# A change to a kernel

A Trainium2 kernel in Tile. Each change is traced through the code before it is run; then its result is given, and at the end why.

## The inputs

From the reference program:

~~~python
D_MODEL = 1024
BATCH = 1
SEQ = 512
DEPTH = 2
GRID_W = 64
CTX_LEN = 256
N_HEADS = 16
HEAD_DIM = D_MODEL // N_HEADS
NA_ROWS = 8
NA_COLS = 16
CONV_WIDTH = 3
FFN_HIDDEN = -(-8 * D_MODEL // (3 * 256)) * 256
EPS = 1e-6
NEG_INF = -1e30
kernel_name = "hybrid_conv_natten_prefix_dit"
_drawn_inputs = setup_inputs
def setup_inputs(seed: int = 0) -> dict:
    key = jax.random.key(seed)
    ks = jax.random.split(key, 18)
    D = D_MODEL
    n_conv = (DEPTH + 1) // 2
    n_attn = DEPTH // 2
    def nrm(k, shape):
        return jax.random.normal(k, shape, jnp.float32)
    def lin(k, shape, fan_in, gain=1.0):
        return nrm(k, shape) * (gain * fan_in ** -0.5)
    def norm_gain(k, shape):
        return 1.0 + 0.05 * nrm(k, shape)
    return {
        "x": nrm(ks[0], (BATCH, SEQ, D)),
        "c": nrm(ks[1], (BATCH, D)),
        "ctx": nrm(ks[2], (BATCH, CTX_LEN, D)),
        "c_ctx": nrm(ks[3], (D,)),
        "w_ada": lin(ks[4], (DEPTH, D, 6 * D), D, 0.5),
        "b_ada": 0.02 * nrm(ks[5], (DEPTH, 6 * D)),
        "norm_mix": norm_gain(ks[6], (DEPTH, D)),
        "norm_ffn": norm_gain(ks[7], (DEPTH, D)),
        "conv_w_in": lin(ks[8], (n_conv, D, 3 * D), D),
        "conv_w": lin(ks[9], (n_conv, CONV_WIDTH, D), CONV_WIDTH),
        "conv_w_out": lin(ks[10], (n_conv, D, D), D),
        "attn_w_qkv": lin(ks[11], (n_attn, D, 3 * D), D),
        "attn_q_norm": norm_gain(ks[12], (n_attn, HEAD_DIM)),
        "attn_k_norm": norm_gain(ks[13], (n_attn, HEAD_DIM)),
        "attn_rpb": 0.02 * nrm(ks[14], (n_attn, N_HEADS, 2 * NA_ROWS - 1, 2 * NA_COLS - 1)),
        "attn_w_out": lin(ks[15], (n_attn, D, D), D),
        "ffn_w_in": lin(ks[16], (DEPTH, D, 2 * FFN_HIDDEN), D),
        "ffn_w_out": lin(ks[17], (DEPTH, FFN_HIDDEN, D), FFN_HIDDEN),
    }
def setup_inputs(seed=0):
    import zlib
    import numpy as np
    out = dict(_drawn_inputs(seed))
    spreads = {}
    factors = {'ctx': 2.89, 'norm_ffn': 2.809, 'attn_q_norm': 8.0, 'attn_k_norm': 8.0, 'attn_rpb': 200.0}
    for name, (base, spread) in spreads.items():
        noise = np.random.default_rng([zlib.crc32(name.encode()), seed]).standard_normal(out[name].shape)
        drawn = base * np.exp(spread * noise) if base else spread * noise
        out[name] = __import__('jax').numpy.asarray(drawn.astype(out[name].dtype))
    for name, factor in factors.items():
        out[name] = (out[name] * factor).astype(out[name].dtype)
    return out
~~~

## The kernel

This version passes the check below. Parts that the changes do not touch are left out, as marked.

~~~python
from contextlib import ExitStack
import numpy as np
import concourse.bass as bass
import concourse.tile as tile
from concourse import mybir
from concourse._compat import with_exitstack
F32 = mybir.dt.float32
F32R = mybir.dt.float32r
AF = mybir.ActivationFunctionType
ALU = mybir.AluOpType
AX = mybir.AxisListType
P = 128
D = 1024
KT = D // P
NX = 512
NC = 256
NH = 16
HD = 64
HID = 2816
HT = HID // P
EPS = 1e-6
BIG = 1e30
V_BADA, V_NMIX, V_NFFN, V_CONV, V_C, V_CC, V_QN, V_KN = 0, 96, 112, 128, 152, 160, 168, 169
V_N = 170
C_ID, C_IND, C_SEL, C_MASK = 0, 128, 160, 288
MASK_AT = {0: (0, 192), 1: (192, 256), 2: (192, 256), 3: (448, 192)}
C_N = C_MASK + 640
@with_exitstack
def dit_kernel(
    ctx: ExitStack,
    tc: tile.TileContext,
    xT: bass.AP,
    ctxT: bass.AP,
    vec: bass.AP,
    cst: bass.AP,
    w_ada: bass.AP,
    conv_w_in: bass.AP,
    conv_w_out: bass.AP,
    attn_w_qkv: bass.AP,
    rpb: bass.AP,
    attn_w_out: bass.AP,
    ffn_w_in: bass.AP,
    ffn_w_out: bass.AP,
    outT: bass.AP,
):
    nc = tc.nc
    const = ctx.enter_context(tc.tile_pool(name="const", bufs=1))
    xr = ctx.enter_context(tc.tile_pool(name="xr", bufs=1))
    hx = ctx.enter_context(tc.tile_pool(name="hx", bufs=1))
    wp = ctx.enter_context(tc.tile_pool(name="wp", bufs=3))
    nrm = ctx.enter_context(tc.tile_pool(name="nrm", bufs=2))
# ... lines 52 to 55 left out
    ident = ct[:, C_ID:C_ID + P]
    ind = ct[:, C_IND:C_IND + 32]
    sel = const.tile([P, P], F32R, name="sel")
    nc.vector.tensor_copy(out=sel, in_=ct[:, C_SEL:C_SEL + P])
    ones = const.tile([P, 32], F32, name="ones")
    nc.vector.memset(ones, 1.0)
    ones2 = const.tile([P, 2, 32], F32, name="ones2")
    nc.vector.memset(ones2, 0.0)
    nc.vector.memset(ones2[:, 0, 0:1], 1.0)
    nc.vector.memset(ones2[:, 1, 1:2], 1.0)
    pick = const.tile([P, 4, P], F32, name="pick")
    nc.vector.memset(pick, 0.0)
    for j in range(4):
        nc.vector.memset(pick[32 * j:32 * j + 1, j, :], 1.0)
    cs = const.tile([P, KT, 32], F32, name="cs")
    nc.vector.memset(cs, 0.0)
    nc.scalar.activation(out=cs[:, :, 0], in_=vt[:, V_C:V_C + KT], func=AF.Silu)
    nc.scalar.activation(out=cs[:, :, 1], in_=vt[:, V_CC:V_CC + KT], func=AF.Silu)
    mod = [const.tile([P, 2, 48], F32, name=f"mod{i}") for i in range(2)]
    gains = {}
    x_t = [xr.tile([P, NX], F32, name=f"x{f}") for f in range(KT)]
    def split(wh, wl, src):
        nc.scalar.copy(out=wh, in_=src)
        nc.vector.tensor_tensor(out=wl, in0=src, in1=wh.bitcast(F32), op=ALU.subtract)
    class Stream:
        def __init__(self, items, ahead):
            self.items, self.ahead, self.i, self.done, self.blocks = items, ahead, 0, [], {}
        def _emit(self):
            key, half, src, nk = self.items[len(self.done)]
            if key not in self.blocks:
                raw = wp.tile([P, 2048], F32, name="raw", tag="raw")
                raw_v = raw[:, :nk * 256].rearrange("p (k c) -> p k c", k=nk)
                nc.sync.dma_start(out=raw_v, in_=src)
                self.blocks = {k: v for k, v in self.blocks.items() if k[0] == key[0]}
                self.blocks[key] = raw_v
            s = self.blocks[key][:, :, half * P:(half + 1) * P]
            wh = wp.tile([P, 8 * P], F32R, name="wh", tag="wh")
            wl = wp.tile([P, 8 * P], F32R, name="wl", tag="wl")
            wh_v = wh[:, :nk * P].rearrange("p (k c) -> p k c", k=nk)
            wl_v = wl[:, :nk * P].rearrange("p (k c) -> p k c", k=nk)
            split(wh_v, wl_v, s)
            self.done.append((wh_v, wl_v))
        def next(self):
            while len(self.done) < min(len(self.items), self.i + 1 + self.ahead):
                self._emit()
            w = self.done[self.i]
            self.done[self.i] = None
            self.i += 1
            return w
    def rows(w, r0, nk, c0):
        return w[r0:r0 + nk * P, c0:c0 + 256].rearrange("(k p) c -> p k c", p=P)
    def mm3(ps, w, hi, lo, nk):
        wh, wl = w
        for k in range(nk):
            nc.tensor.matmul(ps, wh[:, k, :], hi[k], start=(k == 0), stop=False)
            nc.tensor.matmul(ps, wh[:, k, :], lo[k], start=False, stop=False)
            nc.tensor.matmul(ps, wl[:, k, :], hi[k], start=False, stop=(k == nk - 1))
    def mm3s(outs, ws, hi, lo, nk):
        for k in range(nk):
            for ps, (wh, wl) in zip(outs, ws):
                nc.tensor.matmul(ps, wh[:, k, :], hi[k], start=(k == 0), stop=False)
                nc.tensor.matmul(ps, wh[:, k, :], lo[k], start=False, stop=False)
                nc.tensor.matmul(ps, wl[:, k, :], hi[k], start=False, stop=(k == nk - 1))
    class Ada:
# ... lines 120 to 126 stand in the diff
                nc.sync.dma_start(out=raw, in_=w_ada[0, k * P:(k + 1) * P, 0:2048])
                if k == 0:
                    self.ps = self.psum.tile([P, 512], F32, name="ada_ps", tag="ada", bufs=1)
                for j in range(4):
                    nc.tensor.matmul(
                        self.ps[32 * j:32 * j + 32, :], cs[:, k, :], raw[:, j * 512:(j + 1) * 512],
                        start=(k == 0), stop=(k == KT - 1))
                yield k
            self.finish(0, 0)
        def step(self, n=1):
            for _ in range(n):
                if self.pos < len(self.steps):
                    self._step(*self.steps[self.pos])
                    self.pos += 1
        def _step(self, i, q, half):
            raw = wp.tile([P, 2048], F32, name="raw", tag="raw")
            raw = raw.rearrange("p (k c) -> p k c", k=4)
            nc.sync.dma_start(out=raw, in_=w_ada[i, half * 512:(half + 1) * 512, q * 512:(q + 1) * 512].rearrange(
# ... lines 145 to 151 stand in the diff
                    w = cs[:, k, c:c + 1]
                    acc = self.acc[c]
                    if c == 0:
                        if k == 0:
                            nc.vector.tensor_scalar(out=acc, in0=raw[:, kk, :], scalar1=w, scalar2=None, op0=ALU.mult)
                        else:
                            nc.vector.scalar_tensor_tensor(out=acc, in0=raw[:, kk, :], scalar=w, in1=acc,
                                                           op0=ALU.mult, op1=ALU.add)
                    elif k == 0:
                        nc.scalar.activation(out=acc, in_=raw[:, kk, :], func=AF.Copy, scale=w)
                    else:
                        pr = self.pool.tile([P, 512], F32, name="pr", tag="pr", bufs=2)
                        nc.scalar.activation(out=pr, in_=raw[:, kk, :], func=AF.Copy, scale=w)
# ... lines 165 to 175 stand in the diff
        def finish(self, i, g):
            row = nrm.tile([P, 512], F32, name="row", tag="row", bufs=1)
            nc.vector.tensor_copy(out=row, in_=self.ps)
            tp = self.psum.tile([P, 512], F32, name="ada_tp", tag="ada", bufs=1)
            for s in range(4):
                nc.tensor.transpose(out=tp[:, s * P:(s + 1) * P], in_=row[:, s * P:(s + 1) * P], identity=ident)
            tv = tp.rearrange("p (s j m) -> p j s m", s=4, j=4)
            ba = vt[:, V_BADA + i * 48 + g * 16:V_BADA + i * 48 + g * 16 + 16].rearrange("p (j s) -> p j s", j=4)
            for cond in range(2 if i == 0 or g == 0 else 1):
                nc.vector.tensor_tensor(
                    out=mod[i][:, cond, g * 16:g * 16 + 16].rearrange("p (j s) -> p j s", j=4),
                    in0=tv[:, :, :, cond], in1=ba, op=ALU.add)
            if g == 1:
                return
            which = 0 if g == 0 else 1
            base = V_NMIX if which == 0 else V_NFFN
            at = 8 if which == 0 else 32
            gt = const.tile([P, 2, KT], F32, name=f"gain{i}{which}")
            for cond in range(2 if i == 0 or g == 0 else 1):
                nc.vector.scalar_tensor_tensor(
                    out=gt[:, cond, :], in0=mod[i][:, cond, at:at + KT], scalar=1.0,
                    in1=vt[:, base + i * KT:base + (i + 1) * KT], op0=ALU.add, op1=ALU.mult)
            gains[(i, which)] = gt
    def modv(i, cond, which, f):
        return mod[i][:, cond, which * 8 + f:which * 8 + f + 1]
    class Sum:
        def __init__(self, g, n):
            self.n = n
            self.a = nrm.tile([P, n], F32, name=f"acc{g}", tag=f"acc{g}", bufs=1)
            self.b = None
        def add(self, src, f, eng):
            if f == 0:
                nc.scalar.activation(out=self.a, in_=src, func=AF.Square)
                return
            sq = nrm.tile([P, NX], F32, name="sq", tag="sq")[:, :self.n]
            nc.scalar.activation(out=sq, in_=src, func=AF.Square)
            if f < KT - 1:
                eng.tensor_tensor(out=self.a, in0=self.a, in1=sq, op=ALU.add)
            else:
                self.b = sq
    def norm(psum, tag, src, acc, i, which, cond, n):
        ch = n // 4
        st = psum.tile([P, 512], F32, name="st", tag=tag)
        for j in range(4):
            for p, part in enumerate((acc.a, acc.b)):
                nc.tensor.matmul(st[32 * j:32 * j + 32, 0:ch], ones, part[:, j * ch:(j + 1) * ch],
                                 start=(p == 0), stop=(p == 1))
        v = nrm.tile([P, P], F32, name="v", tag="v", bufs=1)[:, :ch]
        y = nrm.tile([P, P], F32, name="y", tag="y", bufs=1)[:, :ch]
        nc.vector.tensor_scalar(out=v, in0=st[:, 0:ch], scalar1=1.0 / D, scalar2=EPS, op0=ALU.mult, op1=ALU.add)
        rsqrt(v, y)
        bc = psum.tile([P, 512], F32, name="bc", tag=tag)
        for j in range(4):
            nc.tensor.matmul(bc[:, j * ch:(j + 1) * ch], pick[:, j, :], y, start=True, stop=True)
        g = gains[(i, which)]
        his, los = [], []
        nm = "x" if cond == 0 else "c"
        for f in range(KT):
            t = nrm.tile([P, NX], F32, name="t", tag="t")[:, :n]
            hi = hx.tile([P, n], F32R, name=f"h{nm}h{f}", tag=f"h{nm}h{f}")
            lo = hx.tile([P, n], F32R, name=f"h{nm}l{f}", tag=f"h{nm}l{f}")
            sh = modv(i, cond, 3 * which, f)
            nc.vector.scalar_tensor_tensor(out=t, in0=src[f], scalar=g[:, cond, f:f + 1], in1=bc[:, :n],
                                           op0=ALU.mult, op1=ALU.mult)
            nc.scalar.activation(out=hi, in_=t, func=AF.Identity, bias=sh)
            nc.vector.scalar_tensor_tensor(out=lo, in0=t, scalar=sh, in1=hi.bitcast(F32),
                                           op0=ALU.add, op1=ALU.subtract)
            his.append(hi)
            los.append(lo)
        return his, los
# ... lines 246 to 251 stand in the diff
    def residual(psum, stream, i, gate, parts, nk, srcs, accs, tail, after_x=None):
        order = []
        for f in range(KT):
            order.append((f, 0))
            if len(parts) == 2 and f < KT - tail:
                order.append((f, 1))
        if len(parts) == 2:
            order += [(f, 1) for f in range(KT - tail, KT)]
        ws = {}
        for f, g in order:
            if f not in ws:
                ws[f] = stream.next()
            tiles, cond, n = parts[g]
            hi, lo = srcs[g]
            ps = psum.tile([P, 512], F32, name="ps", tag="mm")
            mm3(ps[:, :n], ws[f], hi, lo, nk)
            nc.vector.scalar_tensor_tensor(out=tiles[f], in0=ps[:, :n], scalar=modv(i, cond, gate, f),
                                           in1=tiles[f], op0=ALU.mult, op1=ALU.add)
            if accs is not None:
                accs[g].add(tiles[f], f, nc.gpsimd)
            if f == KT - 1 and g == 0 and after_x is not None:
                after_x()
    def new_accs(parts):
        return [Sum(g, n) for g, (_, _, n) in enumerate(parts)]
    class Normed:
        def __init__(self, psum, parts, accs, i, which):
            self.args = (psum, parts, accs, i, which)
            self.h = {}
        def __call__(self, g):
            if g not in self.h:
                psum, parts, accs, i, which = self.args
                t, cond, n = parts[g]
                self.h[g] = norm(psum, "mm", t, accs[g], i, which, cond, n)
            return self.h[g]
    def swiglu(psum, tmp, ap_, i, parts, hs, chunks, ada, accs=None, after_x=None):
        w_in, w_out = ffn_w_in[i], ffn_w_out[i]
        items, t0 = [], 0
        for ci, n_t in enumerate(chunks):
            for pr in range(n_t // 2):
                c = (t0 + 2 * pr) * P
                kg, ku = ((ci, pr), "g"), ((ci, pr), "u")
                for half in range(2):
                    items.append((kg, half, rows(w_in, 0, KT, c), KT))
                    items.append((ku, half, rows(w_in, 0, KT, HID + c), KT))
            for fp in range(KT // 2):
                for half in range(2):
                    items.append((((ci, "o", fp), ""), half, rows(w_out, t0 * P, n_t, fp * 256), n_t))
            t0 += n_t
        st = Stream(items, 1)
        for ci, n_t in enumerate(chunks):
            srcs = [([], []) for _ in parts]
            for tt in range(n_t):
                wg, wu = st.next(), st.next()
                for g, (tiles, cond, n) in enumerate(parts):
                    hi, lo = hs(g)
                    pg = psum.tile([P, 512], F32, name="ps", tag="mm")
                    pu = psum.tile([P, 512], F32, name="ps", tag="mm")
                    mm3s([pg[:, :n], pu[:, :n]], [wg, wu], hi, lo, KT)
                    sg = tmp.tile([P, NX], F32, name="sg", tag="ta")[:, :n]
                    nc.scalar.activation(out=sg, in_=pg[:, :n], func=AF.Silu)
                    nc.vector.tensor_tensor(out=sg, in0=pu[:, :n], in1=sg, op=ALU.mult)
                    ah = ap_.tile([P, n], F32R, name=f"ah{g}", tag=f"ah{g}")
                    al = ap_.tile([P, n], F32R, name=f"al{g}", tag=f"al{g}")
                    split(ah, al, sg)
                    srcs[g][0].append(ah)
                    srcs[g][1].append(al)
                if ada is not None:
                    ada.step()
            last = ci == len(chunks) - 1
            residual(psum, st, i, 5, parts, n_t, srcs, accs if last else None, 2, after_x if last else None)
    with ExitStack() as l0:
        cr = l0.enter_context(tc.tile_pool(name="cr", bufs=1))
        c_t = [cr.tile([P, NC], F32, name=f"c{f}") for f in range(KT)]
        tmp = l0.enter_context(tc.tile_pool(name="tmp0", bufs=2))
        ap0 = l0.enter_context(tc.tile_pool(name="ap0", bufs=8))
        psum = l0.enter_context(tc.tile_pool(name="ps0", bufs=7, space=bass.MemoryType.PSUM))
        ada = Ada(psum, tmp)
        parts = [(x_t, 0, NX), (c_t, 1, NC)]
        accs = new_accs(parts)
        for k in ada.first():
            if k == 2:
                for f in range(KT):
                    nc.sync.dma_start(out=x_t[f], in_=xT[f * P:(f + 1) * P, :])
        for f in range(KT):
            nc.scalar.dma_start(out=c_t[f], in_=ctxT[f * P:(f + 1) * P, :])
        for f in range(KT):
            accs[0].add(x_t[f], f, nc.vector)
        for f in range(KT):
            accs[1].add(c_t[f], f, nc.gpsimd)
        hs = Normed(psum, parts, accs, 0, 0)
        items = []
        w_in = conv_w_in[0]
        for pr in range(KT // 2):
            for half in range(2):
                for part in (1, 2, 0):
                    items.append(((pr, part), half, rows(w_in, 0, KT, part * D + pr * 256), KT))
        for pr in range(KT // 2):
            for half in range(2):
                items.append((("o", pr), half, rows(conv_w_out[0], 0, KT, pr * 256), KT))
# ... lines 351 to 353 left out
        for f in range(KT):
            wc, wu, wb = st.next(), st.next(), st.next()
            for g, (tiles, cond, n) in enumerate(parts):
                pad = 8 if g == 0 else 1
                hi, lo = hs(g)
                pc, pu, pb = [psum.tile([P, 512], F32, name="ps", tag="mm") for _ in range(3)]
                mm3s([pc[:, :n], pu[:, :n], pb[:, :n]], [wc, wu, wb], hi, lo, KT)
                cg = tmp.tile([P, NX], F32, name="cg", tag="ta")[:, :n]
                nc.scalar.copy(out=cg, in_=pc[:, :n])
                z = tmp.tile([P, NX + 16], F32, name="z", tag="tb")[:, :n + 2 * pad]
                nc.vector.tensor_tensor(out=z[:, pad:pad + n], in0=pu[:, :n], in1=cg, op=ALU.mult)
# ... lines 365 to 367 left out
                    nc.gpsimd.tensor_copy(out=z[:, 1:8], in_=z[:, pad + n - 8:pad + n - 1])
                    nc.gpsimd.tensor_copy(out=z[:, pad + n:pad + n + 7], in_=z[:, pad + 1:pad + 8])
                wv = [vt[:, V_CONV + j * KT + f:V_CONV + j * KT + f + 1] for j in range(3)]
                a = tmp.tile([P, NX], F32, name="a", tag="ta")[:, :n]
                nc.vector.tensor_scalar(out=a, in0=z[:, pad:pad + n], scalar1=wv[1], scalar2=None, op0=ALU.mult)
                nc.vector.scalar_tensor_tensor(out=a, in0=z[:, 0:n], scalar=wv[0], in1=a, op0=ALU.mult, op1=ALU.add)
                nc.vector.scalar_tensor_tensor(out=a, in0=z[:, 2 * pad:2 * pad + n], scalar=wv[2], in1=a,
                                               op0=ALU.mult, op1=ALU.add)
                nc.vector.tensor_tensor(out=a, in0=pb[:, :n], in1=a, op=ALU.mult)
                ah = ap0.tile([P, n], F32R, name=f"ah{g}", tag=f"ah{g}")
                al = ap0.tile([P, n], F32R, name=f"al{g}", tag=f"al{g}")
                split(ah, al, a)
                srcs[g][0].append(ah)
# ... lines 381 to 395 stand in the diff
        pa = l1.enter_context(tc.tile_pool(name="pa", bufs=2))
        po = l1.enter_context(tc.tile_pool(name="po", bufs=1))
        psum = l1.enter_context(tc.tile_pool(name="ps1", bufs=3, space=bass.MemoryType.PSUM))
        g8 = po.tile([P, 1], F32, name="g8")
        nc.vector.tensor_scalar(out=g8, in0=vt[:, V_QN:V_QN + 1], scalar1=-(HD ** -0.5), scalar2=None, op0=ALU.mult)
        kn = vt[:, V_KN:V_KN + 1]
        sqc = nrm.tile([P, NX], F32, name="sqc", tag="acc0", bufs=1)
        nc.vector.memset(sqc, 0.0)
        w = attn_w_qkv[0]
        items = []
        for pr in range(KT // 2):
            for half in range(2):
                for part in range(3):
                    items.append(((pr, part), half, rows(w, 0, KT, part * D + pr * 256), KT))
        for pr in range(KT // 2):
# ... lines 411 to 460 stand in the diff
            nk = NC + NX
            for a in range(2):
                own, oth = slice(64 * a, 64 * a + 64), slice(64 - 64 * a, 128 - 64 * a)
                nc.scalar.copy(out=qs[a][own], in_=q_sb[own])
                nc.vector.tensor_tensor(out=qs[a][oth], in0=q_sb[own], in1=qs[a][own].bitcast(F32), op=ALU.subtract)
# ... lines 466 to 540 stand in the diff
            split(h, l, o_t[f])
            oh.append(h)
            ol.append(l)
        accs = new_accs(parts)
        residual(psum, st, 1, 2, parts, KT, [(oh, ol)], accs, 0)
    with ExitStack() as l2:
        tmp = l2.enter_context(tc.tile_pool(name="tmp2", bufs=3))
        ap2 = l2.enter_context(tc.tile_pool(name="ap2", bufs=10))
        psum = l2.enter_context(tc.tile_pool(name="ps2", bufs=8, space=bass.MemoryType.PSUM))
        hs = Normed(psum, parts, accs, 1, 1)
        swiglu(psum, tmp, ap2, 1, parts, hs, (8, 8, 6), None)
        for f in range(KT):
            nc.scalar.dma_start(out=outT[f * P:(f + 1) * P, :], in_=x_t[f])
def _const_table():
# ... lines 555 to 562 left out
    for b, (m0, ln) in MASK_AT.items():
        kc = np.arange(ln) // 8 + max(0, 16 * b - 8)
        start = np.clip(qc + 16 * b - 8, 0, 48)[:, None]
        ok = (kc[None] >= start) & (kc[None] < start + 16)
        t[:, C_MASK + m0:C_MASK + m0 + ln] = np.where(ok, 0.0, BIG)
# ... lines 568 to 570 left out
def kernel(x, c, ctx, c_ctx, w_ada, b_ada, norm_mix, norm_ffn, conv_w_in, conv_w, conv_w_out,
# ... lines 572 to 576 left out
    xT = f(x)[0].reshape(8, 64, D).transpose(2, 1, 0).reshape(D, NX)
    vec = np.concatenate([
        _feat(f(b_ada)), _feat(f(norm_mix)), _feat(f(norm_ffn)), _feat(f(conv_w)), _feat(f(c)), _feat(f(c_ctx)),
        np.tile(f(attn_q_norm)[0], 2)[:, None], np.tile(f(attn_k_norm)[0], 2)[:, None]], axis=1)
# ... lines 581 to 588 left out
    arrays, args = {}, []
    for name, a in ins.items():
        a = np.ascontiguousarray(a)
        arrays[f"in_{name}_dram"] = a
        args.append(nc.dram_tensor(f"in_{name}_dram", a.shape, mybir.dt.from_np(a.dtype), kind="ExternalInput").ap())
    args.append(nc.dram_tensor("out_0_dram", (D, NX), F32, kind="ExternalOutput").ap())
    with _tile.TileContext(nc, schedule_with_timeline_sim=True) as tc:
        dit_kernel(tc, *args)
    r = _run(nc, [arrays], core_ids=[0])
    o = r.results[0]["out_0_dram"]
    return np.ascontiguousarray(o.reshape(D, 64, 8).transpose(2, 1, 0).reshape(1, NX, D))
~~~

## The check

Each version is built for the chip and then run in the instruction-level simulator with its race detector on. The run must end, and the outputs must be finite and agree with the reference within bounds. A version can fail by a data race, a semaphore race, a deadlock, NaN or inf, wrong values, a read of memory that it has not written, or a refusal by the build. The simulator fills memory that was never written with NaN and refuses most reads of bytes that still belong to an earlier tile. Tile gives a tile its slot at its first write; tiles of one tag take their slots in the order in which the code first writes them, while other ready work may be reordered; a deadlock over slots is found when the kernel is built.

## Change 1, to the kernel above

~~~diff
--- before.py
+++ after.py
@@ -120,7 +120,7 @@
         def __init__(self, psum, pool):
             self.psum, self.pool = psum, pool
             self.steps = [(i, q, half) for i in range(2) for q in range(4 if i == 0 else 0, 12) for half in range(2)]
-            self.pos = 0
+            self.pos, self.todo = 0, None
         def first(self):
             for k in range(KT):
                 raw = wp.tile([P, 2048], F32, name="raw", tag="raw")
@@ -145,7 +145,7 @@
                 "(k p) c -> p k c", p=P))
             both = i == 0 or q < 4
             if half == 0:
-                self.acc = [self.pool.tile([P, 512], F32, name=f"aa{c}", tag=f"aa{c}", bufs=1) for c in range(1 + both)]
+                self.acc = [self.pool.tile([P, 512], F32, name=f"aa{c}", tag=f"aa{c}", bufs=2) for c in range(1 + both)]
             for kk in range(4):
                 k = half * 4 + kk
                 for c in range(1 + both):
@@ -165,11 +165,18 @@
                         nc.gpsimd.tensor_tensor(out=acc, in0=acc, in1=pr, op=ALU.add)
             if half == 0:
                 return
+            self.flush()
+            self.todo = (i, q, both, self.acc)
+        def flush(self):
+            if self.todo is None:
+                return
+            i, q, both, accs = self.todo
+            self.todo = None
             j = q % 4
             if j == 0:
                 self.ps = self.psum.tile([P, 512], F32, name="ada_ps", tag="ada", bufs=1)
             for c in range(1 + both):
-                nc.tensor.matmul(self.ps[32 * j:32 * j + 32, :], ones2[:, c, :], self.acc[c],
+                nc.tensor.matmul(self.ps[32 * j:32 * j + 32, :], ones2[:, c, :], accs[c],
                                  start=(c == 0), stop=(c == both))
             if j == 3:
                 self.finish(i, q // 4)
@@ -246,6 +253,11 @@
     def rsqrt(v, y):
         nc.scalar.activation(out=y, in_=v, func=AF.Sqrt)
         nc.vector.reciprocal(out=y, in_=y)
+        newton(v, y)
+    def load_set(i):
+        nc.scalar.add_instruction(mybir.InstLoadActFuncSet(
+            name=nc.get_next_instruction_name(), engine=mybir.EngineType.Activation, act_func_set_id=i))
+    def newton(v, y):
         nc.vector.tensor_tensor(out=v, in0=v, in1=y, op=ALU.mult)
         nc.vector.scalar_tensor_tensor(out=v, in0=v, scalar=-0.5, in1=y, op0=ALU.mult, op1=ALU.mult)
         nc.vector.scalar_tensor_tensor(out=y, in0=v, scalar=1.5, in1=y, op0=ALU.add, op1=ALU.mult)
@@ -381,15 +393,15 @@
                 srcs[g][1].append(al)
             ada.step(2)
         accs = new_accs(parts)
+        ada.flush()
         hs = Normed(psum, parts, accs, 0, 1)
         residual(psum, st, 0, 2, parts, KT, srcs, accs, 2, lambda: hs(0))
         accs = new_accs(parts)
         hs1 = Normed(psum, parts, accs, 1, 0)
         def after():
-            ada.step(48)
+            ada.flush()
             hs1(0)
         swiglu(psum, tmp, ap0, 0, parts, hs, (6, 8, 8), ada, accs, after)
-        hs1(1)
     parts = [(x_t, 0, NX)]
     NK = NC + NX + 64
     with ExitStack() as l1:
@@ -411,50 +423,88 @@
             for half in range(2):
                 items.append(((("o", pr), ""), half, rows(attn_w_out[0], 0, KT, pr * 256), KT))
         st = Stream(items, 1)
-        (xh, xl), (ch, cl) = hs1(0), hs1(1)
+        load_set(6)
         o_t = [po.tile([P, NX], F32, name=f"o{f}") for f in range(KT)]
         def project(pr):
+            r = {}
             wq, wk, wv = st.next(), st.next(), st.next()
+            q_sb = pa.tile([P, NX], F32, name="q_sb", tag="q_sb", bufs=1)
+            k_sb = pa.tile([P, NC + NX], F32, name="k_sb", tag="k_sb", bufs=1)
+            v_sb = pa.tile([P, NC + NX], F32, name="v_sb", tag="v_sb", bufs=1)
+            r.update(q_sb=q_sb, k_sb=k_sb, v_sb=v_sb)
             bias = pa.tile([P, 2, 256], F32, name="bias", tag="bias", bufs=1)
             nc.scalar.dma_start(out=bias, in_=rpb[2 * pr:2 * pr + 2].rearrange("h q k -> q h k"))
+            xh, xl = hs1(0)
+            def take(ps, n, dst, gain, sq):
+                if sq is None:
+                    nc.scalar.copy(out=dst, in_=ps[:, :n])
+                    return
+                nc.scalar.activation(out=sq[:, :n], in_=ps[:, :n], func=AF.Square)
+                nc.scalar.activation(out=dst, in_=ps[:, :n], func=AF.Copy, scale=gain)
+            sq_q = nrm.tile([P, NX], F32, name="sq", tag="sq")
+            sq_k = nrm.tile([P, NX], F32, name="sq", tag="sq")
+            jobs = [(wq, NX, q_sb, g8, sq_q), (wk, NX, k_sb[:, NC:], kn, sq_k), (wv, NX, v_sb[:, NC:], None, None)]
+            if pr == 0:
+                pss = [psum.tile([P, 512], F32, name="ps", tag="mm") for _ in range(3)]
+                mm3s(pss, [wq, wk, wv], xh, xl, KT)
+                for ps, (_, n, dst, gain, sq) in zip(pss, jobs):
+                    take(ps, n, dst, gain, sq)
+                yield r
+            else:
+                for wt, n, dst, gain, sq in jobs:
+                    ps = psum.tile([P, 512], F32, name="ps", tag="mm")
+                    mm3(ps, wt, xh, xl, KT)
+                    take(ps, n, dst, gain, sq)
+                    yield r
+            ch, cl = hs1(1)
+            for wt, n, dst, gain, sq in ((wk, NC, k_sb[:, :NC], kn, sqc), (wv, NC, v_sb[:, :NC], None, None)):
+                ps = psum.tile([P, 512], F32, name="ps", tag="mm")
+                mm3(ps[:, :n], wt, ch, cl, KT)
+                take(ps, n, dst, gain, sq)
+                yield r
+            stt = psum.tile([P, 512], F32, name="stt", tag="mm")
+            for row, sq in ((0, sq_q), (32, sq_k), (64, sqc)):
+                nc.tensor.matmul(stt[row:row + 32, :], ind, sq, start=True, stop=True)
+            v = nrm.tile([P, 512], F32, name="rv", tag="row", bufs=1)[0:96]
+            nc.vector.tensor_scalar(out=v, in0=stt[0:96, :], scalar1=1.0 / HD, scalar2=EPS, op0=ALU.mult, op1=ALU.add)
+            r["v"] = v
             nb = pa.tile([P, 2, 640], F32, name="nb", tag="nb", bufs=1)
             for a in range(2):
                 for b, lo in ((0, 64), (1, 0), (3, 0)):
                     m0, ln = MASK_AT[b]
                     nc.gpsimd.tensor_tensor(out=nb[:, a, m0:m0 + ln], in0=ct[:, C_MASK + m0:C_MASK + m0 + ln],
                                             in1=bias[:, a, lo:lo + ln], op=ALU.subtract)
-            q_sb = pa.tile([P, NX], F32, name="q_sb", tag="q_sb", bufs=1)
-            k_sb = pa.tile([P, NC + NX], F32, name="k_sb", tag="k_sb", bufs=1)
-            v_sb = pa.tile([P, NC + NX], F32, name="v_sb", tag="v_sb", bufs=1)
-            stt = psum.tile([P, 512], F32, name="stt", tag="mm")
-            def one(wt, hi, lo, n, dst, gain, sq, row):
-                ps = psum.tile([P, 512], F32, name="ps", tag="mm")
-                mm3(ps[:, :n], wt, hi, lo, KT)
-                if sq is None:
-                    nc.scalar.copy(out=dst, in_=ps[:, :n])
-                    return
-                nc.scalar.activation(out=sq[:, :n], in_=ps[:, :n], func=AF.Square)
-                nc.scalar.activation(out=dst, in_=ps[:, :n], func=AF.Copy, scale=gain)
-                nc.tensor.matmul(stt[row:row + 32, :], ind, sq, start=True, stop=True)
-            sq_q = nrm.tile([P, NX], F32, name="sq", tag="sq")
-            sq_k = nrm.tile([P, NX], F32, name="sq", tag="sq")
-            one(wq, xh, xl, NX, q_sb, g8, sq_q, 0)
-            one(wk, xh, xl, NX, k_sb[:, NC:], kn, sq_k, 32)
-            one(wk, ch, cl, NC, k_sb[:, :NC], kn, sqc, 64)
-            one(wv, xh, xl, NX, v_sb[:, NC:], None, None, 0)
-            one(wv, ch, cl, NC, v_sb[:, :NC], None, None, 0)
-            v = nrm.tile([P, 512], F32, name="rv", tag="row", bufs=1)[0:96]
+            r["nb"] = nb
+        def operands(r):
+            q_sb, k_sb, v_sb, v = r["q_sb"], r["k_sb"], r["v_sb"], r["v"]
             y = nrm.tile([P, 512], F32, name="ry", tag="t")[0:96]
-            nc.vector.tensor_scalar(out=v, in0=stt[0:96, :], scalar1=1.0 / HD, scalar2=EPS, op0=ALU.mult, op1=ALU.add)
-            rsqrt(v, y)
+            nc.scalar.activation(out=y, in_=v, func=AF.Ln)
+            nc.scalar.activation(out=y, in_=y, func=AF.Exp, scale=-0.5)
+            newton(v, y)
             yh = nrm.tile([P, 512], F32R, name="yh", tag="row", bufs=1)[0:96]
             yl = nrm.tile([P, 512], F32R, name="yl", tag="t")[0:96]
             split(yh, yl, y)
+            vv = pa.tile([P, 6, P], F32, name="vv", tag="vv")
+            t1 = psum.tile([P, 512], F32, name="t1", tag="mm")
+            vx = v_sb[:, NC:]
+            edge = nrm.tile([P, P], F32, name="edge", tag="v", bufs=1)
+            nc.gpsimd.tensor_copy(out=edge[:, 0:64], in_=vx[:, 0:64])
+            nc.gpsimd.tensor_copy(out=edge[:, 64:128], in_=vx[:, NX - 64:NX])
+            for s in range(3):
+                nc.tensor.transpose(out=t1[:, s * P:(s + 1) * P], in_=vx[:, 64 + s * P:64 + (s + 1) * P], identity=ident)
+            nc.tensor.transpose(out=t1[:, 3 * P:4 * P], in_=edge, identity=ident)
+            nc.scalar.copy(out=vv[:, 0:4, :].rearrange("p a b -> p (a b)"), in_=t1)
+            t2 = psum.tile([P, 512], F32, name="t2", tag="mm")
+            for s in range(2):
+                nc.tensor.transpose(out=t2[:, s * P:(s + 1) * P], in_=v_sb[:, s * P:(s + 1) * P], identity=ident)
+            nc.vector.tensor_copy(out=vv[:, 4:6, :].rearrange("p a b -> p (a b)"), in_=t2[:, 0:2 * P])
+            yield
             for row, n, dst in ((0, NX, q_sb), (32, NX, k_sb[:, NC:]), (64, NC, k_sb[:, :NC])):
                 bc = psum.tile([P, 512], F32, name="bc", tag="mm")
                 nc.tensor.matmul(bc[:, :n], sel[row:row + 32, :], yh[row:row + 32, :n], start=True, stop=False)
                 nc.tensor.matmul(bc[:, :n], sel[row:row + 32, :], yl[row:row + 32, :n], start=False, stop=True)
                 nc.vector.tensor_tensor(out=dst, in0=dst, in1=bc[:, :n], op=ALU.mult)
+            yield
             qs = [pa.tile([P, NX], F32R, name=f"qs{a}", tag=f"qs{a}") for a in range(2)]
             kh = [pa.tile([P, NK], F32R, name=f"kh{a}", tag=f"kh{a}") for a in range(2)]
             kl = pa.tile([P, NK], F32R, name="kl", tag="kl")
@@ -466,75 +516,96 @@
                 nc.scalar.copy(out=kh[a][own, :nk], in_=k_sb[own])
                 nc.gpsimd.tensor_copy(out=kh[a][oth, :nk], in_=k_sb[own])
                 nc.vector.tensor_tensor(out=kl[own, :nk], in0=k_sb[own], in1=kh[a][own, :nk].bitcast(F32), op=ALU.subtract)
-                nc.vector.memset(kh[a][:, nk:].bitcast(F32), 0.0)
-            nc.vector.memset(kl[:, nk:].bitcast(F32), 0.0)
-            vv = pa.tile([P, 6, P], F32, name="vv", tag="vv")
-            t1 = psum.tile([P, 512], F32, name="t1", tag="mm")
-            t2 = psum.tile([P, 512], F32, name="t2", tag="mm")
-            vx = v_sb[:, NC:]
-            edge = nrm.tile([P, P], F32, name="edge", tag="v", bufs=1)
-            nc.gpsimd.tensor_copy(out=edge[:, 0:64], in_=vx[:, 0:64])
-            nc.gpsimd.tensor_copy(out=edge[:, 64:128], in_=vx[:, NX - 64:NX])
-            for s in range(3):
-                nc.tensor.transpose(out=t1[:, s * P:(s + 1) * P], in_=vx[:, 64 + s * P:64 + (s + 1) * P], identity=ident)
-            nc.tensor.transpose(out=t1[:, 3 * P:4 * P], in_=edge, identity=ident)
-            for s in range(2):
-                nc.tensor.transpose(out=t2[:, s * P:(s + 1) * P], in_=v_sb[:, s * P:(s + 1) * P], identity=ident)
-            nc.scalar.copy(out=vv[:, 0:4, :].rearrange("p a b -> p (a b)"), in_=t1)
-            nc.vector.tensor_copy(out=vv[:, 4:6, :].rearrange("p a b -> p (a b)"), in_=t2[:, 0:2 * P])
-            return qs, kh, kl, vv, nb
-        def attend(pr, ops):
-            qs, kh, kl, vv, nb = ops
-            for b in range(4):
-                op_ = psum.tile([P, 512], F32, name="op", tag="op", bufs=1)
-                w0 = NC + max(0, P * b - 64)
-                m0, ln = MASK_AT[b]
-                tot = NC + ln
-                for a in range(2):
-                    own = slice(64 * a, 64 * a + 64)
-                    s = psum.tile([P, 512], F32, name="s", tag="s", bufs=2)
-                    bs = slice(b * P, (b + 1) * P)
-                    def keys(t):
-                        return bass.AP(tensor=t.tensor, offset=t.offset, ap=[t.ap[0], [w0, 2], [1, 256]])
-                    nc.tensor.matmul(s, qs[a][:, bs], keys(kh[a]), start=True, stop=False)
-                    nc.tensor.matmul(s, qs[a][own, bs], keys(kl[own]), start=False, stop=True)
-                    mn = pa.tile([P, 4], F32, name="mn", tag="mn", bufs=4)
-                    nc.vector.tensor_reduce(out=mn[:, 0:1], in_=s[:, 0:NC], op=ALU.min, axis=AX.X)
-                    nc.vector.tensor_tensor_reduce(out=s[:, NC:tot], in0=s[:, NC:tot], in1=nb[:, a, m0:m0 + ln],
-                                                   scale=1.0, scalar=mn[:, 0:1], op0=ALU.add, op1=ALU.min,
-                                                   accum_out=mn[:, 1:2])
-                    pt = pa.tile([P, 512], F32, name="pt", tag="pt")
-                    nc.scalar.activation(out=pt[:, :tot], in_=s[:, :tot], func=AF.Exp, scale=-1.0, bias=mn[:, 1:2],
-                                         accum_out=mn[:, 2:3])
-                    nc.vector.reciprocal(out=mn[:, 3:4], in_=mn[:, 2:3])
-                    nc.vector.tensor_scalar(out=pt[:, :tot], in0=pt[:, :tot], scalar1=mn[:, 3:4], scalar2=None,
-                                            op0=ALU.mult)
-                    tp = psum.tile([P, 512], F32, name="tp", tag="tp", bufs=2)
-                    tps = pa.tile([P, 512], F32, name="tps", tag="tps")
-                    if b == 0:
-                        tl = [(0, 0, P, 4), (P, 0, P, 5), (NC, 0, 64, 3), (NC + 64, 0, P, 0)]
-                    elif b == 3:
-                        tl = [(0, 0, P, 4), (P, 0, P, 5), (NC, 0, P, 2), (NC + 64, 64, P, 3)]
-                    else:
-                        tl = [(0, 0, P, 4), (P, 0, P, 5), (NC, 0, P, b - 1), (NC + P, 0, P, b)]
-                    for j, (c0, p0, p1, vi) in enumerate(tl):
-                        nc.tensor.transpose(out=tp[0:p1, j * P:(j + 1) * P], in_=pt[:, c0:c0 + p1], identity=ident)
-                    if b == 0:
-                        nc.scalar.copy(out=tps[:, 0:2 * P], in_=tp[:, 0:2 * P])
-                        nc.scalar.copy(out=tps[0:64, 2 * P:3 * P], in_=tp[0:64, 2 * P:3 * P])
-                        nc.scalar.copy(out=tps[:, 3 * P:4 * P], in_=tp[:, 3 * P:4 * P])
-                    else:
-                        nc.scalar.copy(out=tps, in_=tp)
-                    for j, (c0, p0, p1, vi) in enumerate(tl):
-                        nc.tensor.matmul(op_[own, 0:P], vv[p0:p1, vi, own], tps[p0:p1, j * P:(j + 1) * P],
-                                         start=(j == 0), stop=(j == 3))
-                nc.vector.tensor_copy(out=o_t[pr][:, b * P:(b + 1) * P], in_=op_[:, 0:P])
-        ops = project(0)
+                nc.gpsimd.memset(kh[a][:, nk:].bitcast(F32), 0.0)
+            nc.gpsimd.memset(kl[:, nk:].bitcast(F32), 0.0)
+            r["ops"] = (qs, kh, kl, vv, r["nb"])
+        def keys(t, w0):
+            return bass.AP(tensor=t.tensor, offset=t.offset, ap=[t.ap[0], [w0, 2], [1, 256]])
+        def scores(r, b, a):
+            qs, kh, kl, vv, nb = r["ops"]
+            w0 = NC + max(0, P * b - 64)
+            m0, ln = MASK_AT[b]
+            tot = NC + ln
+            own = slice(64 * a, 64 * a + 64)
+            bs = slice(b * P, (b + 1) * P)
+            s = psum.tile([P, 512], F32, name="s", tag="s", bufs=2)
+            nc.tensor.matmul(s, qs[a][:, bs], keys(kh[a], w0), start=True, stop=False)
+            nc.tensor.matmul(s, qs[a][own, bs], keys(kl[own], w0), start=False, stop=True)
+            mn = pa.tile([P, 4], F32, name="mn", tag="mn", bufs=4)
+            nc.vector.tensor_reduce(out=mn[:, 0:1], in_=s[:, 0:NC], op=ALU.min, axis=AX.X)
+            nc.vector.tensor_tensor_reduce(out=s[:, NC:tot], in0=s[:, NC:tot], in1=nb[:, a, m0:m0 + ln],
+                                           scale=1.0, scalar=mn[:, 0:1], op0=ALU.add, op1=ALU.min,
+                                           accum_out=mn[:, 1:2])
+            pt = pa.tile([P, 512], F32, name="pt", tag="pt")
+            nc.scalar.activation(out=pt[:, :tot], in_=s[:, :tot], func=AF.Exp, scale=-1.0, bias=mn[:, 1:2],
+                                 accum_out=mn[:, 2:3])
+            nc.vector.reciprocal(out=mn[:, 3:4], in_=mn[:, 2:3])
+            nc.vector.tensor_scalar(out=pt[:, :tot], in0=pt[:, :tot], scalar1=mn[:, 3:4], scalar2=None, op0=ALU.mult)
+            return pt
+        def mean(r, b, a, pt, op_):
+            vv = r["ops"][3]
+            own = slice(64 * a, 64 * a + 64)
+            tp = psum.tile([P, 512], F32, name="tp", tag="tp", bufs=2)
+            tps = pa.tile([P, 512], F32, name="tps", tag="tps")
+            if b == 0:
+                tl = [(0, 0, P, 4), (P, 0, P, 5), (NC + 64, 0, P, 0), (NC, 0, 64, 3)]
+            elif b == 3:
+                tl = [(0, 0, P, 4), (P, 0, P, 5), (NC, 0, P, 2), (NC + 64, 64, P, 3)]
+            else:
+                tl = [(0, 0, P, 4), (P, 0, P, 5), (NC, 0, P, b - 1), (NC + P, 0, P, b)]
+            for j, (c0, p0, p1, vi) in enumerate(tl):
+                nc.tensor.transpose(out=tp[0:p1, j * P:(j + 1) * P], in_=pt[:, c0:c0 + p1], identity=ident)
+            if b == 0:
+                nc.scalar.copy(out=tps[:, 0:3 * P], in_=tp[:, 0:3 * P])
+                nc.scalar.copy(out=tps[0:64, 3 * P:4 * P], in_=tp[0:64, 3 * P:4 * P])
+            else:
+                nc.scalar.copy(out=tps, in_=tp)
+            for j, (c0, p0, p1, vi) in enumerate(tl):
+                nc.tensor.matmul(op_[own, 0:P], vv[p0:p1, vi, own], tps[p0:p1, j * P:(j + 1) * P],
+                                 start=(j == 0), stop=(j == 3))
+        def drain(gen):
+            out = None
+            for out in gen:
+                pass
+            return out
+        oh, ol = [], []
+        r = drain(project(0))
+        drain(operands(r))
+        nxt = drain(project(1))
         for pr in range(KT):
-            nxt = project(pr + 1) if pr + 1 < KT else None
-            attend(pr, ops)
-            ops = nxt
-        oh, ol = [], []
+            side = []
+            if pr + 1 < KT:
+                side.append(operands(nxt))
+            if pr + 2 < KT:
+                side.append(project(pr + 2))
+            cur, after = r, None
+            def fill():
+                nonlocal after
+                while side:
+                    try:
+                        v = next(side[0])
+                        if v is not None:
+                            after = v
+                        return
+                    except StopIteration:
+                        side.pop(0)
+            units = [(b, a) for b in range(4) for a in range(2)]
+            pts = {}
+            op_ = None
+            for u in range(len(units) + 1):
+                if u < len(units):
+                    pts[u] = scores(cur, *units[u])
+                if u > 0:
+                    b, a = units[u - 1]
+                    if a == 0:
+                        op_ = psum.tile([P, 512], F32, name="op", tag="op", bufs=1)
+                    mean(cur, b, a, pts.pop(u - 1), op_)
+                    if a == 1:
+                        nc.vector.tensor_copy(out=o_t[pr][:, b * P:(b + 1) * P], in_=op_[:, 0:P])
+                fill()
+            while side:
+                fill()
+            r, nxt = nxt, after
         for f in range(KT):
             h = hx.tile([P, NX], F32R, name=f"hxh{f}", tag=f"hxh{f}")
             l = hx.tile([P, NX], F32R, name=f"hxl{f}", tag=f"hxl{f}")
~~~

### Trace

1. Diff in order.
 - `Ada.__init__` adds `todo`. Tags `aa0`/`aa1` go from 1 to 2 slots.
 - `_step` ends in `flush()` plus `todo`; `flush` does the four-row PSUM matmuls into tag `ada` and calls `finish`.
 - `rsqrt` is split into `newton`; `load_set` emits an activation-table load.
 - In l0, `ada.flush()` comes before `Normed`; `after()` loses `ada.step(48)` and gets `ada.flush()`; the line `hs1(1)` goes.
 - In l1, `load_set(6)`; `project` and `operands` become generators using `pa`, `nrm` tags `sq`, `row`, `t`, `v`, and PSUM tag `mm` (3 slots).
 - `scores`/`mean` replace `attend`, with tags `s`, `tp`, `op`, `pt`, `tps`, `mn`; the b == 0 transposes are reordered; a new software pipeline drives them.

2. Accumulator slots. Can a new `aa` overwrite one waiting in `todo`? Quarter q allocates at half 0 while `todo` still holds quarter q-1: two live, two slots. At half 1 `self.flush()` reads q-1, then `self.todo = (i, q, both, self.acc)`. Quarter q+1 takes the slot of q-1, whose last reader was traced in that flush. `accs` in the tuple keeps the tile objects apart. Closed.

3. Does every quarter get flushed? `self.steps` holds, for i=0, q = 4..11 in two halves = 16 entries, and for i=1, q = 0..11 in two halves = 24 entries: 40 in all. The conv loop calls `ada.step(2)` for eight f: 16, exactly i=0. `ada.flush()` after the loop then handles q=11, j=3, so `finish(0, 2)` sets `gains[(0, 1)]` before `hs` needs it. That half holds.

4. For i=1 the printed steps are those in `swiglu`: `ada.step()` once per `tt`, over chunks (6, 8, 8) = 22 calls. Those are entries 0..21, q = 0..10 in both halves. q = 11 is entries 22 and 23. The old `after()` had `ada.step(48)`, which would consume any remainder; `_step` is bounded by `if self.pos < len(self.steps)`. The new `after()` has only `ada.flush()`, which flushes q=10 (j=2): the matmul for rows 64..95 happens, `if j == 3` is false, and `finish(1, 2)` is not called.

5. Who needs that group? `finish(i, 2)` sets which=1, writes `mod[1][:, 0, 32:48]` and stores `gains[(1, 1)]`. In l2, `hs = Normed(psum, parts, accs, 1, 1)` leads to `norm(..., 1, 1, ...)` and `g = gains[(i, which)]`. With no entry the lookup raises while the kernel is being built. The l2 `swiglu` passes `None` for `ada`, and no later `step` is printed. Lines 351 to 353 are left out and lie before the conv loop; two further step calls there would bring the count to 40. On the printed lines the count is 38.

6. The removed `hs1(1)`. It stood inside `with ExitStack() as l0`, so the context norm ran while `cr`, `ps0` and `tmp0` were open. `Normed.args` stores the l0 `psum`, and `parts` there includes `(c_t, 1, NC)`. `after()` calls only `hs1(0)`. The first call with g=1 is now `ch, cl = hs1(1)` in `project(0)`, under l1.

7. At that point what does `norm` touch? `psum.tile([P, 512], F32, name="st", tag=tag)` asks pool `ps0` for a tile, after its `with` has ended; `bc` likewise. `src[f]` is `c_t[f]`, from the ended pool `cr`. PSUM cannot hold both pools: `ps0` is 7 `mm` + 1 `ada` = 8 banks; `ps1` is 3 `mm` + 2 `s` + 2 `tp` + 1 `op` = 8 banks, and the Trainium skill on PSUM gives 8 banks per partition. Only the cached `hs1(0)` is safe. This is a second fault, whose exact manifestation (refused allocation, or a read of given-up bytes) the code does not settle.

8. Sum buffer in that norm: `accs[1].b` is a `sq` tile. `sq_q` and `sq_k` are first written before the late norm in code; `sq_k` needs the slot of that `b`, released after the `st` matmul, which does not depend on `sq_k`. No cycle from `sq` alone.

9. `nb` has one slot, and `project(1)` is drained before pair 0's scores. Does it deadlock? nb(1) waits for the eight scores of pair 0; those need nb(0), qs(0), kh(0), kl(0), all from earlier work. bias(2) waits on nb(1). Nothing in pair 0 waits on nb(1), so there is no cycle.

10. `q_sb`, `k_sb`, `v_sb` with one slot: `side` runs `operands(nxt)` to its end before `project(pr + 2)`, so the old tiles are read before the next take. `row`: rv, then yh after `newton` consumes v, then the next rv. Closed.

11. Pipeline: `pt` has two slots, scores u and mean u-1: live u-1 and u only. `op_` lasts two units in one slot. For b == 0 the 64-row transpose moved to column block 3; the copy reads 0:3P in full and rows 0:64 of block 3, and the matmul uses `tps[0:64]`. No unwritten bytes.

12. `qs`, `kh`, `vv` have two slots: pair pr reads one while operands(pr+1) writes the other; pad memsets moved to GpSimd target SBUF, which is legal. Sqrt in the late norm follows `load_set(6)`; the Trainium skill on ScalarE says the compiler places loads before activations that need them, so this is not taken as a fault.

13. Weighing: two faults are met while the kernel is traced. The context norm asks a closed pool for PSUM and reads closed-pool tiles; it comes first. Then the missing quarter leaves `gains[(1, 1)]` absent, an error on any schedule if the unseen three lines add no steps. Both point to a refusal at build; a deadlock or stale read from the closed pool is the weaker alternative.

Verdict before the run: the build refuses it (chance of passing: 10 in 100).

### Result

The version was refused by the build.

~~~text
AssertionError: assertion failed: !self.released
  line 568, in drain: for out in gen:
  line 459, in project: ch, cl = hs1(1)
  line 296, in __call__: self.h[g] = norm(psum, "mm", t, accs[g], i, which, cond, n)
  line 225, in norm: st = psum.tile([P, 512], F32, name="st", tag=tag)
~~~

## Trying a fix

Steps 6 and 7 found it: the released pool is `ps0`, asked for `st` at line 225 through `hs1(1)` at line 459; this fix returns the removed `hs1(1)` to l0. Steps 4 and 5 found the two missing steps; the bounded `ada.step(48)` is put before the flush.

~~~diff
--- before.py
+++ after.py
@@ -400,7 +400,9 @@
         hs1 = Normed(psum, parts, accs, 1, 0)
         def after():
+            ada.step(48)
             ada.flush()
             hs1(0)
         swiglu(psum, tmp, ap0, 0, parts, hs, (6, 8, 8), ada, accs, after)
+        hs1(1)
     parts = [(x_t, 0, NX)]
     NK = NC + NX + 64
~~~

The context norm is cached while `ps0` and `cr` are open, and any remaining steps end in `finish(1, 2)`. The chief risk is hidden space: with two slots for `aa0` and `aa1`, the printed SBUF tiles in l0 come to about 216,360 bytes per partition, against roughly 212,992 usable by the Trainium skill on SBUF. One slot each gave about 212,264. A refusal over space is therefore quite possible. Chance of passing: 42 in 100.

The patched version was refused by the build.

~~~text
ValueError: Not enough space for pool "ap0" with 48 kb per partition, max_allocated=0 in MemoryType.SB. There was 44.53125 kb per partition left
  Pool allocated at kernel.py:338
  line 669, in kernel: dit_kernel(tc, *args)
~~~

### A second try, on top of the first

The run shows the first fault gone: the released pool is not met again, and a space fault that it hid now shows. Pool `ap0` needs 48 kb per partition and 44.53125 kb were left, 3.46875 short. `ap0` is unchanged: eight slots for `ah0`, `al0` at 2 kb and `ah1`, `al1` at 1 kb. Change 1 raised `bufs` of `aa0` and `aa1` to 2, and each slot is 512 floats, so `tmp0` grew by 4 kb. One slot each leaves 48.53125. This repair has the waiting quarter read before its slot is rewritten: `self.flush()` goes before the new accumulators at half 0. The matmuls still wait past their own step. Fewer `ap0` slots would not do: a chunk of eight holds eight pairs.

~~~diff
--- before.py
+++ after.py
@@ -146,5 +146,6 @@
             both = i == 0 or q < 4
             if half == 0:
-                self.acc = [self.pool.tile([P, 512], F32, name=f"aa{c}", tag=f"aa{c}", bufs=2) for c in range(1 + both)]
+                self.flush()
+                self.acc = [self.pool.tile([P, 512], F32, name=f"aa{c}", tag=f"aa{c}", bufs=1) for c in range(1 + both)]
             for kk in range(4):
                 k = half * 4 + kk
@@ -166,5 +167,4 @@
             if half == 0:
                 return
-            self.flush()
             self.todo = (i, q, both, self.acc)
         def flush(self):
~~~

`ap0` now fits with 0.53125 kb to spare, and every reader of an `aa` tile is traced before the next write of its slot. The last quarters are still flushed after the conv loop and in `after()`. The pools of l1 hold the same printed tile sizes as before change 1, so their space should hold. What remains unseen is the new attention pipeline: its slot order, the inserted table load and the values through `AF.Ln`. Chance of passing: 77 in 100.

The patched version passed the check.

The run confirms both patches together, in the simulator only, as the patched version was not run on a chip. It cures the two faults that the builds reported. It gives up the second `aa0` and `aa1` slots, some of the delay before each flush in `_step`, and the late `hs1(1)`. `ada.step(48)` was not tested alone: whether steps remain rests on lines 351 to 353. The first forecast's totals likewise took `vt` and `ct` from left-out lines.

## Why change 1 failed

A tile can be requested only while its pool is open. The rule comes from the message; the extent of the pool comes from the code. Before the change, the call for g=1 stood inside `with ExitStack() as l0`, so PSUM and `c_t` were both open, and later calls returned the cached tiles. Sending only the PSUM request to `l1` would still leave the sources in the closed `cr`.

The second rule is space: the pools open together share the partition, so a slot added in one is missing in another opened beside it. The second message gives this, and the Trainium skill on SBUF gives the limit. Before the change, one slot for each accumulator tag kept `ap0` within it. The flush at half 0 lets a quarter wait beyond its own step and still be read before its slot is written again.

On a chip. The build refuses this version, so no program exists and nothing reaches a chip.

The trace in hindsight. The forecast of a build refusal was right. Steps 6 and 7 decided it. In step 1 "four-row" is loose, since each matmul in `flush` writes one block of 32 rows. The result settles the doubt in step 7: the allocation is refused first.

The fault of steps 4 and 5 was not reached, since the build stopped earlier. The count of 22 calls against 24 entries holds, and the group is missing unless lines 351 to 353 step twice. The patched version does not depend on them, since `ada.step(48)` takes whatever remains.

The trace missed a further fault. Step 2 rightly found that two slots suffice for the accumulators' lifetimes, but did not count what the added slots cost in SBUF. So the "two faults" of step 13 were not all: the second build was refused over space.

To carry over. When a change defers a cached or lazy call past the end of a `with` block, list every pool that the stored object still holds, PSUM and SBUF sources alike, and check that each is still open at the new first call. When a change adds slots, add their bytes to those of every pool open at the same time.
